# A change to a kernel

A Trainium2 kernel in Tile. Each change is traced through the code before it is run; then its result is given, and at the end why.

## The inputs

From the reference program:

~~~python
D_MODEL = 1024
BATCH = 1
SEQ = 1024
DEPTH = 1
CTX_LEN = 256
GRID_W = 64
GLA_HEADS = 4
GLA_DK = 128
GLA_DV = 256
GLA_KW = GLA_HEADS * GLA_DK
GLA_VW = GLA_HEADS * GLA_DV
GATE_RANK = 16
GATE_NORM = 16.0
CHUNK = 64
ROPE_BASE = 10000.0
POOL_WINDOWS = (2, 4, 8, 16)
POOL_GROUPS = 4
POOL_W = D_MODEL
POOL_GW = POOL_W // POOL_GROUPS
EPS = 1e-6
IN_SPLITS = (GLA_KW, GLA_KW, GLA_VW, GLA_VW, GATE_RANK, GATE_RANK, POOL_W, POOL_W, D_MODEL, D_MODEL)
D_IN = 2 * GLA_KW + 2 * GLA_VW + 2 * GATE_RANK + 2 * POOL_W + 2 * D_MODEL
kernel_name = "hybrid_gla_pool_prefix_dit"
_drawn_inputs = setup_inputs
def setup_inputs(seed: int = 0) -> dict:
    key = jax.random.key(seed)
    ks = jax.random.split(key, 24)
    f32 = jnp.float32
    nrm = lambda k, s, sc: jax.random.normal(k, s, f32) * sc
    return {
        "x": nrm(ks[0], (BATCH, SEQ, D_MODEL), 1.0),
        "c": nrm(ks[1], (BATCH, D_MODEL), 1.0),
        "ctx": nrm(ks[2], (BATCH, CTX_LEN, D_MODEL), 1.0),
        "c_ctx": nrm(ks[3], (D_MODEL,), 1.0),
        "w_mod": nrm(ks[4], (DEPTH, D_MODEL, 3 * D_MODEL), D_MODEL ** -0.5),
        "b_mod": nrm(ks[5], (DEPTH, 3 * D_MODEL), 0.01),
        "norm_g": 1.0 + nrm(ks[6], (DEPTH, D_MODEL), 0.1),
        "w_in": nrm(ks[7], (DEPTH, D_MODEL, D_IN), D_MODEL ** -0.5),
        "w_gate_up_f": nrm(ks[8], (DEPTH, GATE_RANK, GLA_KW), GATE_RANK ** -0.5),
        "b_gate_f": jax.random.uniform(ks[9], (DEPTH, GLA_KW), f32, 1.0, 5.0),
        "w_gate_up_b": nrm(ks[10], (DEPTH, GATE_RANK, GLA_KW), GATE_RANK ** -0.5),
        "b_gate_b": jax.random.uniform(ks[11], (DEPTH, GLA_KW), f32, 1.0, 5.0),
        "gla_norm_g": 1.0 + nrm(ks[12], (DEPTH, GLA_DV), 0.1),
        "w_pool": nrm(ks[13], (DEPTH, POOL_GROUPS, POOL_GW, POOL_GW), POOL_GW ** -0.5),
        "pool_scale": 1.0 + nrm(ks[14], (DEPTH, POOL_W), 0.1),
        "w_branch_a": nrm(ks[15], (DEPTH, GLA_VW, D_MODEL), GLA_VW ** -0.5),
        "w_branch_b": nrm(ks[16], (DEPTH, POOL_W, D_MODEL), POOL_W ** -0.5),
        "w_out": nrm(ks[17], (DEPTH, D_MODEL, D_MODEL), D_MODEL ** -0.5),
        "final_norm_g": 1.0 + nrm(ks[18], (D_MODEL,), 0.1),
    }
def setup_inputs(seed=0):
    import zlib
    import numpy as np
    out = dict(_drawn_inputs(seed))
    spreads = {}
    factors = {'b_mod': 4.914}
    for name, (base, spread) in spreads.items():
        noise = np.random.default_rng([zlib.crc32(name.encode()), seed]).standard_normal(out[name].shape)
        drawn = base * np.exp(spread * noise) if base else spread * noise
        out[name] = __import__('jax').numpy.asarray(drawn.astype(out[name].dtype))
    for name, factor in factors.items():
        out[name] = (out[name] * factor).astype(out[name].dtype)
    return out
~~~

## The kernel

This version passes the check below.

~~~python
from contextlib import ExitStack
import numpy as np
import concourse.bass as bass
import concourse.tile as tile
from concourse import mybir
from concourse._compat import with_exitstack
F32 = mybir.dt.float32
F32R = mybir.dt.float32r
U8 = mybir.dt.uint8
AF = mybir.ActivationFunctionType
ALU = mybir.AluOpType
P = 128
D = 1024
KT = D // P
L = 1024
LC = 256
NH = 4
HALF = 512
CPH = HALF // P
INV_NORM = 1.0 / 16.0
EPS = 1e-6
LEVELS = (64, 32, 16, 8, 4, 2, 1)
WINDOWS = (2, 4, 8, 16)
PAD = 8
O_Q, O_K, O_V, O_ZA, O_LR, O_UB, O_ZB, O_GA, O_GB = 0, 512, 1024, 2048, 3072, 3104, 4128, 5152, 6176
R_C, R_CC, R_BSH, R_BSC, R_NG, R_PS, R_BF, R_BB, R_GG, N_ROWS = 0, 8, 16, 24, 32, 40, 48, 52, 56, 58
C_ID, C_ONE, C_M, C_CNT, N_CONST = 0, 128, 256, 258, 284
BUFS = dict(h=32, wr=2, wh=4, wl=4, z=2, t8=1, lr=4, s2=8, sw=2, v=8, qk=8, bx=2, A=2, kt=2, S=6, S0=4, on=1,
            tb=4, dec=4, r2=4)
BANKS = dict(pj=3, sc=2, o=1, st=1, tr=1)
@with_exitstack
def hybrid_kernel(ctx: ExitStack, tc: tile.TileContext, x, ctx_in, rows, w_mod, b_gate_row,
                  w_in, w_up_f, w_up_b, w_pool, w_a, w_b, w_out, fin_g, consts, masks, rope, out):
    nc = tc.nc
    sb = ctx.enter_context(tc.tile_pool(name="sb", bufs=1))
    ps = ctx.enter_context(tc.tile_pool(name="ps", bufs=1, space=bass.MemoryType.PSUM))
    dr = ctx.enter_context(tc.tile_pool(name="dr", bufs=1, space=bass.MemoryType.DRAM))
    n_tiles = [0]
    def T(tag, shape, dt=F32):
        n_tiles[0] += 1
        return sb.tile(shape, dt, name=f"{tag}_{n_tiles[0]}", tag=tag, bufs=BUFS[tag])
    def PT(tag):
        n_tiles[0] += 1
        return ps.tile([P, HALF], F32, name=f"p{tag}_{n_tiles[0]}", tag=tag, bufs=BANKS[tag])
    def const(name, shape, dt=F32):
        return sb.tile(shape, dt, name=name)
    def act(out, in_, func=AF.Copy, **kw):
        return nc.scalar.activation(out, in_, func, **kw)
    def tt(out, a, b, op):
        return nc.vector.tensor_tensor(out=out, in0=a, in1=b, op=op)
    def ts(out, a, s1, op0, s2=None, op1=None):
        if op1 is None:
            return nc.vector.tensor_scalar(out=out, in0=a, scalar1=s1, scalar2=None, op0=op0)
        return nc.vector.tensor_scalar(out=out, in0=a, scalar1=s1, scalar2=s2, op0=op0, op1=op1)
    def stt(out, a, s, b, op0, op1):
        return nc.vector.scalar_tensor_tensor(out=out, in0=a, scalar=s, in1=b, op0=op0, op1=op1)
    def mm(out, lhsT, rhs, start, stop):
        return nc.tensor.matmul(out, lhsT=lhsT, rhs=rhs, start=start, stop=stop)
    def load(out, in_):
        return nc.sync.dma_start(out=out, in_=in_)
    def split(hi, lo, src):
        act(hi, src)
        tt(lo, src, hi.bitcast(F32), ALU.subtract)
    def chunks(ap, n=P):
        return ap.rearrange("p (c n) -> p c n", n=n)
    cst = const("cst", [P, N_CONST])
    load(cst, consts)
    ident = cst[:, C_ID:C_ID + P]
    ones = cst[:, C_ONE:C_ONE + P]
    m_lo = cst[:, C_M:C_M + 1]
    m_sgn = cst[:, C_M + 1:C_M + 2]
    rows_sb = T("on", [N_ROWS, P])
    load(rows_sb, rows)
    cols = const("cols", [P, N_ROWS])
    pcol = PT("tr")
    nc.tensor.transpose(pcol[:, :N_ROWS], rows_sb, ident[:N_ROWS, :N_ROWS])
    silc = const("silc", [P, KT, 2])
    act(silc.rearrange("p k s -> p s k"), chunks(pcol[:, R_C:R_C + 16], KT), AF.Silu)
    act(cols, pcol[:, :N_ROWS])
    b1 = const("b1", [P, KT])
    ts(b1, cols[:, R_BSC:R_BSC + KT], 1.0, ALU.add)
    mhalf = const("mhalf", [P, 1])
    nc.vector.memset(mhalf, -0.5)
    msk = const("msk", [P, len(LEVELS), P], U8)
    pow_in = const("pow_in", [P, 10])
    rstd0 = const("rstd0", [P, 10])
    ssq = const("ssq", [P, 10, 2])
    junk = T("A", [P, HALF])
    xs = [None] * 10
    def load_x(t, tags):
        src = ctx_in[t * P:(t + 1) * P] if t < 2 else x[(t - 2) * P:(t - 1) * P]
        xs[t] = [T(tags[dh], [P, HALF]) for dh in range(2)]
        for dh in range(2):
            load(xs[t][dh], src[:, dh * HALF:(dh + 1) * HALF])
    def normalise(t):
        for dh in range(2):
            act(junk, xs[t][dh], AF.Square, accum_out=ssq[:, t, dh:dh + 1])
        tt(pow_in[:, t:t + 1], ssq[:, t, 0:1], ssq[:, t, 1:2], ALU.add)
        ts(pow_in[:, t:t + 1], pow_in[:, t:t + 1], 1.0 / D, ALU.mult, EPS, ALU.add)
        nc.gpsimd.tensor_tensor(out=rstd0[:, t:t + 1], in0=pow_in[:, t:t + 1], in1=mhalf, op=ALU.pow)
        for dh in range(2):
            ts(xs[t][dh], xs[t][dh], rstd0[:, t:t + 1], ALU.mult)
    def load_half(g):
        for t in range(4):
            load_x(2 + g * 4 + t, [("v", "qk")[g]] * 2)
        for t in range(4):
            normalise(2 + g * 4 + t)
    def low_rank_weights():
        wraw = T("wr", [P, KT, 32])
        load(wraw, w_in[:, O_LR:O_LR + 32].rearrange("(k p) n -> p k n", p=P))
        wlh, wll = T("wh", [P, KT, 32], F32R), T("wl", [P, KT, 32], F32R)
        split(wlh, wll, wraw)
        wlr = T("z", [P, KT, 2, 2, 2, 16], F32R)
        for d in range(2):
            for part, srcw in enumerate((wlh, wll)):
                for rep in range(2):
                    act(wlr[:, :, d, part, rep, :], srcw[:, :, d * 16:(d + 1) * 16].bitcast(F32))
        wup = T("wr", [P, HALF])
        for rep in range(4):
            load(wup[rep * 16:(rep + 1) * 16], w_up_f)
            load(wup[64 + rep * 16:64 + (rep + 1) * 16], w_up_b)
        wup_hi, wup_lo = T("lr", [P, HALF], F32R), T("lr", [P, HALF], F32R)
        split(wup_hi, wup_lo, wup)
        return wlr, wup_hi, wup_lo
    sA = const("sA", [P, KT, 2])
    shA = const("shA", [P, KT, 2])
    pmt = PT("o")
    sil4 = const("sil4", [P, KT, 4])
    nc.gpsimd.memset(sil4, 0.0)
    act(sil4[:, :, 0:2], silc)
    cs4 = const("cs4", [P, KT, 4], F32R)
    split(cs4[:, :, 0:2], cs4[:, :, 2:4], silc)
    for b in range(4):
        s_, half_ = b % 2, b // 2
        c0 = s_ * D + half_ * HALF
        pm = PT("st" if b % 2 else "tr")
        if b == 2:
            wlr, wup_hi, wup_lo = low_rank_weights()
            for t in range(2):
                load_x(t, ["S0", "S0"])
            for t in range(2):
                normalise(t)
        for kt in range(KT):
            w = T("h", [P, HALF])
            load(w, w_mod[kt * P:(kt + 1) * P, c0:c0 + HALF])
            if kt % 2 == 0:
                mm(pm[:4], sil4[:, kt, :], w, kt == 0, kt == KT - 1)
                continue
            hi, lo = T("wh", [P, HALF], F32R), T("wl", [P, HALF], F32R)
            split(hi, lo, w)
            mm(pm[:4], cs4[:, kt, :], hi, kt == 0, False)
            mm(pm[:4], cs4[:, kt, :], lo, False, kt == KT - 1)
        mrow = T("on", [4, HALF])
        act(mrow, pm[:4])
        for i in range(4):
            nc.tensor.transpose(pmt[:, b * 16 + i * 4:b * 16 + i * 4 + 4], mrow[:, i * P:(i + 1) * P], ident[:4, :4])
        mv = chunks(pmt[:, b * 16:b * 16 + 16], 4)
        ks = slice(half_ * 4, half_ * 4 + 4)
        col4 = lambda ap: chunks(ap, 1).to_broadcast([P, 4, 2])
        if s_ == 0:
            tt(shA[:, ks, :], mv[:, :, 2:4], col4(cols[:, R_BSH + half_ * 4:R_BSH + half_ * 4 + 4]), ALU.add)
            tt(shA[:, ks, :], shA[:, ks, :], mv[:, :, 0:2], ALU.add)
        else:
            tt(sA[:, ks, :], mv[:, :, 2:4], col4(b1[:, ks]), ALU.add)
            tt(sA[:, ks, :], sA[:, ks, :], mv[:, :, 0:2], ALU.add)
            tt(sA[:, ks, :], sA[:, ks, :], col4(cols[:, R_NG + half_ * 4:R_NG + half_ * 4 + 4]), ALU.mult)
    def modulate(kt, t0, n, c, ptag):
        pt = PT(ptag)
        for i in range(n // P):
            nc.tensor.transpose(pt[:, i * P:(i + 1) * P],
                                xs[t0 + i][kt // 4][:, (kt % 4) * P:(kt % 4 + 1) * P], ident)
        return pt[:, :n], sA[:, kt, c:c + 1], shA[:, kt, c:c + 1]
    hc = [None] * KT
    for kt in range(KT):
        if kt % 2 == 0:
            hc2 = T("s2", [P, 2, LC])
        hc[kt] = hc2[:, kt % 2, :]
        pt, sc_c, sh_c = modulate(kt, 0, LC, 1, "pj" if kt % 2 else "sc")
        act(hc[kt], pt, AF.Identity, scale=sc_c, bias=sh_c)
    hH = [[None] * KT for _ in range(2)]
    hL = [[None] * KT for _ in range(2)]
    def latent_half(g):
        for kt in range(KT):
            hH[g][kt], hL[g][kt] = T("h", [P, HALF], F32R), T("h", [P, HALF], F32R)
            pt, sc_c, sh_c = modulate(kt, 2 + g * 4, HALF, 0, "sc")
            hf = T("kt", [P, HALF])
            if kt % 2:
                act(hf, pt, AF.Identity, scale=sc_c, bias=sh_c)
                act(hH[g][kt], hf)
            else:
                act(hH[g][kt], pt, AF.Identity, scale=sc_c, bias=sh_c)
                ts(hf, pt, sc_c, ALU.mult, sh_c, ALU.add)
            tt(hL[g][kt], hf, hH[g][kt].bitcast(F32), ALU.subtract)
    def wslot(src, shape, col_scale=None):
        _, nk, n = shape
        per = HALF // n
        parts = []
        with tc.high_priority():
            raw = T("wr", shape)
            load(raw, src)
            if col_scale is not None:
                tt(raw, raw, col_scale.rearrange("p (k n) -> p k n", k=1).to_broadcast(shape), ALU.mult)
            for k0 in range(0, nk, per):
                kn = min(per, nk - k0)
                hi, lo = T("wh", [P, kn, n], F32R), T("wl", [P, kn, n], F32R)
                split(hi, lo, raw[:, k0:k0 + kn, :])
                parts += [(hi[:, i, :], lo[:, i, :]) for i in range(kn)]
        return parts
    def wcols(w, c0, n=P):
        return w[:, c0:c0 + n].rearrange("(k p) n -> p k n", p=P)
    def wquad(w, c0, col_scale=None):
        parts = []
        for kh in range(2):
            src = w[kh * HALF:(kh + 1) * HALF, c0:c0 + 256]
            parts += wslot(src.rearrange("(k p) n -> p k n", p=P), [P, 4, 256], col_scale)
        return parts
    def proj_t(w, rhs_hi, rhs_lo, n):
        pt = PT("pj")
        nk = len(w)
        for k in range(nk):
            whi, wlo = w[k]
            mm(pt[:, :n], whi, rhs_hi[k], k == 0, False)
            mm(pt[:, :n], whi, rhs_lo[k], False, False)
            mm(pt[:, :n], wlo, rhs_hi[k], False, k == nk - 1)
        return pt
    def proj_n(w, lhs_hi, lhs_lo, tok):
        pt = PT("pj")
        for k in range(KT):
            whi, wlo = w[k]
            mm(pt[:, :256], lhs_hi[k][:, tok], whi, k == 0, False)
            mm(pt[:, :256], lhs_hi[k][:, tok], wlo, False, False)
            mm(pt[:, :256], lhs_lo[k][:, tok], whi, False, k == KT - 1)
        return pt
    R = [None] * 3
    def low_rank(seg, rh, rl):
        n = LC if seg == 0 else HALF
        pt = PT("pj")
        for k in range(KT):
            wl_k = wlr[:, k].rearrange("p d a r n -> p (d a r n)")
            if seg == 0:
                mm(pt[:, :n], wl_k.bitcast(F32), rh[k], k == 0, k == KT - 1)
            else:
                mm(pt[:, :n], wl_k, rh[k], k == 0, False)
                mm(pt[:, :n], wl_k, rl[k], False, k == KT - 1)
        hi_t, t_t = T("sw", [P, HALF], F32R), T("sw", [P, HALF])
        act(hi_t[:, :n], pt[:, :n])
        act(t_t[:, :n], pt[:, :n], scale=m_lo)
        R[seg] = T("lr", [P, HALF], F32R)
        stt(R[seg][:, :n], hi_t[:, :n].bitcast(F32), m_sgn, t_t[:, :n], ALU.mult, ALU.add)
    def gate_in(pt, h, d, seg, n):
        rr = R[seg][64 * d:64 * d + 64, :n]
        for i, w in enumerate((wup_hi, wup_lo)):
            mm(pt, w[64 * d:64 * d + 64, h * P:(h + 1) * P], rr, i == 0, i == 1)
        return cols[:, R_BF + 4 * d + h:R_BF + 4 * d + h + 1]
    def scan(out, src, init):
        nc.vector.tensor_tensor_scan(out=out, data0=ones[:, :out.shape[-1]], data1=src, initial=init,
                                     op0=ALU.mult, op1=ALU.add)
    S0 = [None] * NH
    def ctx_gates():
        e = T("t8", [P, NH, 2, LC])
        xm = [T("bx", [P, 2, 2, LC]) for _ in range(2)]
        for h in range(NH):
            pt = PT("o")
            for d in range(2):
                pd = pt[:, d * LC:(d + 1) * LC]
                bcol = gate_in(pd, h, d, 0, LC)
                act(e[:, h, d, :], pd, AF.Abs, bias=bcol)
                ts(xm[h // 2][:, h % 2, d, :], pd, bcol, ALU.add, 0.0, ALU.min)
        act(e, e, AF.Exp, scale=-1.0)
        act(e, e, AF.Ln, bias=1.0)
        for h in range(NH):
            ls = xm[h // 2][:, h % 2]
            tt(ls, ls, e[:, h], ALU.subtract)
            for c in range(2):
                c0, c1 = c * P, (c + 1) * P
                scan(e[:, h, 0, c0:c1], ls[:, 0, c0:c1], e[:, h, 0, c0 - 1:c0] if c else 0.0)
            scan(e[:, h, 1, 1:P], ls[:, 1, 0:P - 1], 0.0)
            scan(e[:, h, 1, P:LC], ls[:, 1, P - 1:LC - 1], e[:, h, 1, P - 1:P])
        nc.gpsimd.memset(e[:, :, 1, 0:1], 0.0)
        return e
    def transpose_k(src, tag):
        pt = PT("tr")
        for i in range(CPH):
            nc.tensor.transpose(pt[:, i * P:(i + 1) * P], src[:, i * P:(i + 1) * P], ident)
        kT = T(tag, [P, CPH, P])
        act(kT, chunks(pt))
        return kT
    def ctx_weights(src, shape):
        n_ctx[0] += 1
        w = T("z" if n_ctx[0] % 3 == 2 else "wr", shape)
        load(w, src)
        return w
    n_ctx = [0]
    def ctx_proj(h):
        wk = ctx_weights(wcols(w_in, O_K + h * P), [P, KT, P])
        pc = PT("pj")
        for k in range(KT):
            mm(pc[:, :LC], wk[:, k, :], hc[k], k == 0, k == KT - 1)
        kc = T("s2", [P, LC])
        act(kc, pc[:, :LC])
        vc = T("S", [P, 2, 256])
        pv = chunks(PT("pj"), 256)
        wv = []
        for kh in range(2):
            src = w_in[kh * HALF:(kh + 1) * HALF, O_V + h * 256:O_V + (h + 1) * 256]
            wv.append(ctx_weights(src.rearrange("(k p) n -> p k n", p=P), [P, 4, 256]))
        for t in range(2):
            for k in range(KT):
                mm(pv[:, t, :], hc[k][:, t * P:(t + 1) * P], wv[k // 4][:, k % 4, :], k == 0, k == KT - 1)
        act(vc, pv)
        return kc, vc
    def ctx_state(h, kc, vc):
        bc, xc = e_ctx[:, h, 0, :], e_ctx[:, h, 1, :]
        kk = T("bx", [P, 2, LC])
        tt(kk[:, 0, :], bc[:, LC - 1:LC].to_broadcast([P, LC]), bc, ALU.subtract)
        act(kk[:, 0, :], kk[:, 0, :], AF.Exp, scale=INV_NORM)
        act(kk[:, 1, :], xc, AF.Exp, scale=INV_NORM)
        tt(kk, kk, kc.rearrange("p (d n) -> p d n", d=1).to_broadcast([P, 2, LC]), ALU.mult)
        kT = transpose_k(kk.rearrange("p d n -> p (d n)"), "on")
        pt = PT("st")
        for d in range(2):
            for c in range(2):
                mm(pt[:, d * 256:(d + 1) * 256], kT[:, d * 2 + c, :], vc[:, c, :], c == 0, c == 1)
        S0[h] = T("S0", [P, 2, 256])
        act(S0[h], chunks(pt, 256))
    def rope_apply(pt, hf, scale):
        q = T("qk", [P, HALF])
        act(q, pt, scale=scale)
        sw = T("sw", [P, HALF])
        for a in range(2):
            for b in range(2):
                o = a * 64 + b * 32
                i = a * 64 + (1 - b) * 32
                load(sw[o:o + 32], q[i:i + 32])
        sl = slice(hf * HALF, (hf + 1) * HALF)
        tt(q, q, cosT[:, sl], ALU.mult)
        tt(sw, sw, sinT[:, sl], ALU.mult)
        tt(q, q, sw, ALU.add)
        return q
    def head_proj(h):
        st = {"q": [None, None], "k": [None, None], "v": []}
        wv = wquad(w_in, O_V + h * 256)
        for t in range(8):
            if t % 2 == 0:
                vt = T("v", [P, 2, 256])
            pt = proj_n(wv, hH[t // CPH], hL[t // CPH], slice((t % CPH) * P, (t % CPH + 1) * P))
            act(vt[:, t % 2, :], pt[:, :256])
            st["v"].append(vt[:, t % 2, :])
        wk = wslot(wcols(w_in, O_K + h * P), [P, KT, P])
        for hf in range(2):
            st["k"][hf] = rope_apply(proj_t(wk, hH[hf], hL[hf], HALF), hf, 1.0)
        wq = wslot(wcols(w_in, O_Q + h * P), [P, KT, P])
        for hf in range(2):
            st["q"][hf] = rope_apply(proj_t(wq, hH[hf], hL[hf], HALF), hf, float(P) ** -0.5)
        return st
    def gates(h):
        e, xm, tb = [None, None], [None, None], [None, None]
        for hf in (1, 0):
            e[hf] = T("bx", [P, 2, HALF])
            xm[hf] = [T("s2", [P, HALF]) for _ in range(2)]
            for d in range(2):
                pt = PT("pj")
                bcol = gate_in(pt, h, d, hf + 1, HALF)
                act(e[hf][:, d, :], pt, AF.Abs, bias=bcol)
                ts(xm[hf][d], pt, bcol, ALU.add, 0.0, ALU.min)
        for hf in (1, 0):
            act(e[hf], e[hf], AF.Exp, scale=-1.0)
        for hf in (1, 0):
            act(e[hf], e[hf], AF.Ln, bias=1.0)
        for hf in (1, 0):
            for d in range(2):
                tt(xm[hf][d], xm[hf][d], e[hf][:, d, :], ALU.subtract)
            bt, xt = e[hf][:, 0, :], e[hf][:, 1, :]
            for c in range(CPH):
                c0, c1 = c * P, (c + 1) * P
                scan(xt[:, c0 + 1:c1], xm[hf][1][:, c0:c1 - 1], 0.0)
                scan(bt[:, c0:c1], xm[hf][0][:, c0:c1], 0.0)
            nc.gpsimd.memset(chunks(xt)[:, :, 0:1], 0.0)
            tb[hf] = T("tb", [P, CPH])
            tt(tb[hf], chunks(xt)[:, :, P - 1], chunks(xm[hf][1])[:, :, P - 1], ALU.add)
        return [t[:, 0, :] for t in e], [t[:, 1, :] for t in e], tb
    def scaled_exp(dst, src, k):
        act(dst, src, AF.Exp, scale=INV_NORM)
        tt(dst, dst, k, ALU.mult)
    def level_scores(hl, li, A, q, k, B, X):
        nb = HALF // (2 * hl)
        Bv, Xv = chunks(B, 2 * hl), chunks(X, 2 * hl)
        bm = Bv[:, :, hl - 1:hl].to_broadcast([P, nb, hl])
        xm = Xv[:, :, hl:hl + 1].to_broadcast([P, nb, hl])
        eq = T("s2", [P, HALF])
        eqv = chunks(eq, 2 * hl)
        tt(eqv[:, :, hl:], Bv[:, :, hl:], bm, ALU.subtract)
        tt(eqv[:, :, :hl], xm, Xv[:, :, :hl], ALU.subtract)
        scaled_exp(eq, eq, q)
        ek = k
        if hl > 1:
            ek = T("s2", [P, HALF])
            ekv = chunks(ek, 2 * hl)
            tt(ekv[:, :, :hl], bm, Bv[:, :, :hl], ALU.subtract)
            tt(ekv[:, :, hl:], Xv[:, :, hl:], xm, ALU.subtract)
            scaled_exp(ek, ek, k)
        pl = PT("sc")
        for c in range(CPH):
            cs = slice(c * P, (c + 1) * P)
            mm(pl[:, cs], ek[:, cs], eq[:, cs], True, True)
        nc.vector.copy_predicated(A, msk[:, li:li + 1, :].to_broadcast([P, CPH, P]), chunks(pl))
    def gla(h, st):
        q, k, v = st["q"], st["k"], st["v"]
        B, X, TB = gates(h)
        wz = [wslot(wcols(w_in, O_ZA + h * 256 + m * P), [P, KT, P]) for m in range(2)]
        ga = [T("z", [P, L + 2 * PAD]) for _ in range(2)]
        for m in range(2):
            for hf in range(2):
                act(ga[m][:, hf * HALF:(hf + 1) * HALF], proj_t(wz[m], hH[hf], hL[hf], HALF))
            act(ga[m][:, :L], ga[m][:, :L], AF.Silu)
        ST = [T("S", [P, 2, 256]) for _ in range(6)]
        slots = [t[:, i, :] for t in ST for i in range(2)]
        Sb = slots[:7] + [S0[h][:, 1, :]]
        Sf = [S0[h][:, 0, :]] + slots[7:11] + slots[:3]
        dec = [None, None]
        for hf in (1, 0):
            dec[hf] = T("dec", [P, 2, CPH])
            act(dec[hf][:, 0, :], chunks(B[hf])[:, :, P - 1], AF.Exp, scale=INV_NORM)
            act(dec[hf][:, 1, :], TB[hf], AF.Exp, scale=INV_NORM)
        for hf in (1, 0):
            kb = T("s2", [P, HALF])
            scaled_exp(kb, X[hf], k[hf])
            kT = transpose_k(kb, "kt")
            for c in range(CPH - 1, -1, -1):
                ch = hf * CPH + c
                if ch == 0:
                    continue
                if c % 2 == 1:
                    pt = chunks(PT("st"), 256)
                mm(pt[:, c % 2, :], kT[:, c, :], v[ch], True, True)
                stt(Sb[ch - 1], Sb[ch], dec[hf][:, 1, c:c + 1], pt[:, c % 2, :], ALU.mult, ALU.add)
        for hf in range(2):
            A = T("A", [P, CPH, P])
            pd = PT("sc")
            for c in range(CPH):
                cs = slice(c * P, (c + 1) * P)
                mm(pd[:, cs], k[hf][:, cs], q[hf][:, cs], True, True)
            stt(A, chunks(pd), 2.0, ident.rearrange("p (c n) -> p c n", c=1).to_broadcast([P, CPH, P]),
                ALU.mult, ALU.mult)
            for li, hl in enumerate(LEVELS):
                level_scores(hl, li, A, q[hf], k[hf], B[hf], X[hf])
            qf = T("s2", [P, HALF])
            scaled_exp(qf, B[hf], q[hf])
            qb = T("s2", [P, HALF])
            tt(chunks(qb), chunks(TB[hf], 1).to_broadcast([P, CPH, P]), chunks(X[hf]), ALU.subtract)
            scaled_exp(qb, qb, q[hf])
            kf = T("s2", [P, HALF])
            tt(chunks(kf), chunks(B[hf])[:, :, P - 1:P].to_broadcast([P, CPH, P]), chunks(B[hf]), ALU.subtract)
            scaled_exp(kf, kf, k[hf])
            kT = transpose_k(kf, "kt")
            for c in range(CPH):
                ch = hf * CPH + c
                if ch == 7:
                    continue
                if c % 2 == 0:
                    pt = chunks(PT("st"), 256)
                mm(pt[:, c % 2, :], kT[:, c, :], v[ch], True, True)
                stt(Sf[ch + 1], Sf[ch], dec[hf][:, 0, c:c + 1], pt[:, c % 2, :], ALU.mult, ALU.add)
            for cp in range(2):
                po = chunks(PT("o"), 256)
                on = T("on", [P, 2, 256])
                r2 = T("r2", [P, 3, 2])
                for j in range(2):
                    c = cp * 2 + j
                    ch = hf * CPH + c
                    cs = slice(c * P, (c + 1) * P)
                    mm(po[:, j, :], A[:, c, :], v[ch], True, False)
                    mm(po[:, j, :], qf[:, cs], Sf[ch], False, False)
                    mm(po[:, j, :], qb[:, cs], Sb[ch], False, True)
                    act(on[:, j, :], po[:, j, :], AF.Square, accum_out=r2[:, 0, j:j + 1])
                ts(r2[:, 1, :], r2[:, 0, :], 1.0 / 256, ALU.mult, EPS, ALU.add)
                nc.gpsimd.tensor_tensor(out=r2[:, 2, :], in0=r2[:, 1, :], in1=mhalf.to_broadcast([P, 2]), op=ALU.pow)
                for j in range(2):
                    act(on[:, j, :], po[:, j, :], scale=r2[:, 2, j:j + 1])
                ptr = PT("tr")
                for m in range(2):
                    for j in range(2):
                        nc.tensor.transpose(ptr[:, m * 256 + j * P:m * 256 + (j + 1) * P],
                                            on[:, j, m * P:(m + 1) * P], ident)
                for m in range(2):
                    ch = hf * CPH + cp * 2
                    gs = ga[m][:, ch * P:(ch + 2) * P]
                    stt(gs, ptr[:, m * 256:(m + 1) * 256], cols[:, R_GG + m:R_GG + m + 1], gs,
                        ALU.mult, ALU.mult)
        for m in range(2):
            load(ga_dram[2 * h + m], ga[m][:, :L])
    low_rank(0, hc, None)
    kv = [ctx_proj(0)]
    load_half(0)
    e_ctx = ctx_gates()
    latent_half(0)
    load_half(1)
    kv.append(ctx_proj(1))
    low_rank(1, hH[0], hL[0])
    latent_half(1)
    ctx_state(0, *kv[0])
    ctx_state(1, *kv[1])
    kv.append(ctx_proj(2))
    low_rank(2, hH[1], hL[1])
    kv.append(ctx_proj(3))
    ctx_state(2, *kv[2])
    ctx_state(3, *kv[3])
    msk_f = T("t8", [P, len(LEVELS), P])
    load(msk_f, masks)
    nc.vector.tensor_copy(msk, msk_f)
    rope_t = T("t8", [P, 2, L])
    load(rope_t, rope)
    cosT, sinT = rope_t[:, 0, :], rope_t[:, 1, :]
    ga_dram = [dr.tile([P, L], F32, name=f"ga{i}") for i in range(2 * NH)]
    st = head_proj(0)
    for h in range(NH):
        gla(h, st)
        if h + 1 < NH:
            st = head_proj(h + 1)
    def pool_gate(g):
        zb = [[None, None], [None, None]]
        for m in range(2):
            wz = wslot(wcols(w_in, O_ZB + g * 256 + m * P), [P, KT, P])
            for hf in range(2):
                zb[m][hf] = T("qk", [P, HALF])
                act(zb[m][hf], proj_t(wz, hH[hf], hL[hf], HALF), AF.Silu)
        return zb
    gb_dram = [dr.tile([P, L], F32, name=f"gb{i}") for i in range(KT)]
    cnt0 = [C_CNT + sum(WINDOWS[:g]) - g for g in range(4)]
    def pool_u(g):
        u = T("t8", [P, 2, L + 2 * PAD])
        nc.gpsimd.memset(u[:, :, :PAD], 0.0)
        nc.gpsimd.memset(u[:, :, PAD + L:], 0.0)
        for m in range(2):
            wu = wslot(wcols(w_in, O_UB + g * 256 + m * P), [P, KT, P])
            for hf in range(2):
                act(u[:, m, PAD + hf * HALF:PAD + (hf + 1) * HALF], proj_t(wu, hH[hf], hL[hf], HALF))
        return u
    def pool_diff(g, u):
        w = WINDOWS[g]
        half = w // 2
        s = [T("z", [P, L + 2 * PAD]) for _ in range(2)]
        a, b = 1, PAD + L + 7
        tt(s[0][:, a:b], u[:, a - 1:b - 1], u[:, a:b], ALU.add)
        cur, step = 0, 1
        while step * 2 < w:
            a, b = a + step, b - step
            tt(s[1 - cur][:, a:b], s[cur][:, a - step:b - step], s[cur][:, a + step:b + step], ALU.add)
            cur, step = 1 - cur, step * 2
        sv = s[cur][:, PAD:PAD + L]
        for c0, n, t0 in ((cnt0[g], half, 0), (cnt0[g] + half, half - 1, L - half + 1)):
            if n:
                tt(sv[:, t0:t0 + n], sv[:, t0:t0 + n], cst[:, c0:c0 + n], ALU.mult)
        stt(sv, sv, 1.0 / w, u[:, PAD:PAD + L], ALU.mult, ALU.subtract)
        res = []
        for hf in range(2):
            res.append((T("s2", [P, HALF], F32R), T("s2", [P, HALF], F32R)))
            split(*res[hf], sv[:, hf * HALF:(hf + 1) * HALF])
        return res
    def pool_mix(g, d, zb):
        wp = wslot(w_pool[g].rearrange("(k p) n -> p k n", p=P), [P, 2, 256])
        for m in range(2):
            kt = 2 * g + m
            wpm = [tuple(t[:, m * P:(m + 1) * P] for t in pair) for pair in wp]
            for hf in range(2):
                pt = proj_t(wpm, [d[i][hf][0] for i in range(2)], [d[i][hf][1] for i in range(2)], HALF)
                z_ = zb[m][hf]
                stt(z_, pt, cols[:, R_PS + kt:R_PS + kt + 1], z_, ALU.mult, ALU.mult)
                load(gb_dram[kt][:, hf * HALF:(hf + 1) * HALF], z_)
    OPS = ("R11", "T2", "T3", "T1", "R21", "T4", "R22")
    t8_row = [None]
    def slot2(tag, dt=F32R):
        if tag == "bx":
            big = T("bx", [P, 2, HALF], dt)
            return big[:, 0, :], big[:, 1, :]
        if tag == "t8":
            if t8_row[0] is None:
                t8_row[0] = T("t8", [P, 2, L + 2 * PAD], dt)
                row = t8_row[0][:, 0, :]
            else:
                row, t8_row[0] = t8_row[0][:, 1, :], None
            return row[:, :HALF], row[:, HALF:L]
        if tag == "z":
            big = T("z", [P, L + 2 * PAD], dt)
            return big[:, :HALF], big[:, HALF:L]
        return T(tag, [P, HALF], dt), T(tag, [P, HALF], dt)
    def half(ap, hf):
        return ap[:, hf * HALF:(hf + 1) * HALF]
    def f(t):
        return t.bitcast(F32)
    def block_operands(o, val):
        def put(n, v):
            if n not in o:
                o[n] = slot2(tags[n])
                split(*o[n], v)
        r11, r12, r22, r21, tags = val
        put("R11", r11)
        tt(r11, r12, r11, ALU.subtract)
        tt(r12, r22, r12, ALU.subtract)
        put("R22", r22)
        tt(r22, r22, r11, ALU.subtract)
        put("R21", r21)
        tt(r21, r21, r22, ALU.subtract)
        for n, v in (("T2", r22), ("T3", r12), ("T1", r11), ("T4", r21)):
            put(n, v)
        return o
    def operands_h(g, tags, temps):
        k0, k1 = 2 * g, 2 * g + 1
        o = {"R11": (hH[0][k0], hL[0][k0]), "R21": (hH[0][k1], hL[0][k1]), "R22": (hH[1][k1], hL[1][k1])}
        val = [T(t, [P, HALF]) for t in temps]
        for v, (hf, kt) in zip(val, ((0, k0), (1, k0), (1, k1), (0, k1))):
            tt(v, f(hH[hf][kt]), f(hL[hf][kt]), ALU.add)
        return block_operands(o, val + [tags])
    def operands_dram(g, src, tags):
        k0, k1 = 2 * g, 2 * g + 1
        val = [T("qk", [P, HALF]) for _ in range(4)]
        for v, (hf, kt) in zip(val, ((0, k0), (1, k0), (1, k1), (0, k1))):
            load(v, half(src[kt], hf))
        return block_operands({}, val + [tags])
    n_pieces = [0]
    def block_weights(w, c0):
        raw = [T("wr", [P, 4, 256]) for _ in range(2)]
        for j in range(2):
            load(raw[j], w[:, c0:c0 + 256].rearrange("(g j p) n -> j p g n", j=2, p=P)[j])
        (l11, l21), (l12, l22) = [(r[:, :, :P], r[:, :, P:]) for r in raw]
        def piece():
            n_pieces[0] += 1
            th, tl = (("wh", "wl"), ("wh", "wl"), ("qk", "qk"))[n_pieces[0] % 3]
            return T(th, [P, 4, P], F32R), T(tl, [P, 4, P], F32R)
        res = {}
        def put(n, v):
            res[n] = piece()
            split(*res[n], v)
        put("L11", l11)
        s1 = T("on", [P, 4, P])
        tt(s1, l21, l22, ALU.add)
        tt(l21, l11, l21, ALU.subtract)
        tt(l11, s1, l11, ALU.subtract)
        put("S2", l11)
        put("S3", l21)
        put("S1", s1)
        put("L12", l12)
        tt(l12, l12, l11, ALU.subtract)
        put("L22", l22)
        put("S4", l12)
        return res
    PRODUCTS = (("L11", "R11"), ("S2", "T2"), ("S3", "T3"), ("S1", "T1"), ("L12", "R21"), ("L22", "T4"), ("S4", "R22"))
    BANK_CYCLE = ("pj", "sc", "pj", "sc", "pj")
    n_banks = [0]
    def block_product(w, c0, ops, outs, post, by_rows=False):
        with tc.high_priority():
            wt = block_weights(w, c0)
        (o11, o12), (o21, o22) = outs
        def part(pt, i, g):
            (a_hi, a_lo), (x_hi, x_lo) = wt[PRODUCTS[i][0]], ops[g][PRODUCTS[i][1]]
            mm(pt, a_hi[:, g, :], x_hi, g == 0, False)
            mm(pt, a_hi[:, g, :], x_lo, False, False)
            mm(pt, a_lo[:, g, :], x_hi, False, g == 3)
        def take(pt, i):
            if i == 0:
                act(o11, pt)
            elif i == 1:
                tt(o12, o11, pt, ALU.add)
            elif i == 2:
                tt(o21, o12, pt, ALU.add)
            elif i == 3:
                tt(o22, o21, pt, ALU.add)
                tt(o12, o12, pt, ALU.add)
                post(1, 1)
            elif i == 4:
                tt(o11, o11, pt, ALU.add)
                post(0, 0)
            elif i == 5:
                tt(o21, o21, pt, ALU.add)
                post(1, 0)
            else:
                tt(o12, o12, pt, ALU.add)
                post(0, 1)
        if by_rows:
            banks = [PT(t) for t in ("pj", "pj", "pj", "sc", "sc", "o", "st")]
            for g in range(4):
                for i in range(7):
                    part(banks[i], i, g)
            for i in range(7):
                take(banks[i], i)
            return
        for i in range(7):
            n_banks[0] += 1
            pt = PT(BANK_CYCLE[n_banks[0] % 5])
            for g in range(4):
                part(pt, i, g)
            take(pt, i)
    h_tags = {"T2": ["v"] * 4, "T3": ["lr", "lr", "S0", "S0"], "T1": ["S", "S", "S", "A"], "T4": ["bx", "bx", "kt", "sw"]}
    h_ops = []
    order = (3, 2, 1, 0)
    zb, u = pool_gate(order[0]), pool_u(order[0])
    for i, g in enumerate(order):
        d = [pool_diff(g, u[:, m, :]) for m in range(2)]
        if i < 3:
            zb_next, u = pool_gate(order[i + 1]), pool_u(order[i + 1])
        pool_mix(g, d, zb)
        zb = zb_next
        h_ops.append(operands_h(i, {n: t[i] for n, t in h_tags.items()}, ("A", "A", "sw", "sw") if i < 3 else ["qk"] * 4))
    def release_order(tags):
        return [tags[n][g] for n in OPS for g in range(4)]
    def op_tags(lists):
        return {n: [lists[g][i] for g in range(4)] for i, n in enumerate(OPS)}
    freed = release_order(dict(h_tags, R11=["h"] * 4, R21=["h"] * 4, R22=["h"] * 4))
    b_tags = op_tags([["h"] * 4 + ["t8"] * 2 + ["z"], freed[:7], freed[7:14], freed[14:21]])
    spare = freed[21:]
    sg_dram = [[dr.tile([P, L], F32, name=f"sg{i}_{m}") for m in range(KT)] for i in range(2)]
    mb_dram = [dr.tile([P, L], F32, name=f"mb{m}") for m in range(KT)]
    def out_tiles():
        return [[T("s2", [P, HALF]) for _ in range(2)] for _ in range(2)]
    gate = T("z", [P, L + 2 * PAD])[:, :D]
    nc.gpsimd.memset(gate, 0.0)
    load(gate[0:1, :], b_gate_row)
    def gate_pair(i, mp):
        outs = out_tiles()
        def post(m, hf):
            act(outs[m][hf], outs[m][hf], AF.Sigmoid)
            load(half(sg_dram[i][2 * mp + m], hf), outs[m][hf])
        block_product(w_in, (O_GB, O_GA)[i] + mp * 256, h_ops, outs, post)
    def gb_operands(g):
        return operands_dram(g, gb_dram, {n: b_tags[n][g] for n in OPS})
    gb_ops = []
    for i in range(2):
        for mp in range(4):
            gate_pair(i, mp)
            if (i, mp) == (1, 1):
                gb_ops.append(gb_operands(0))
            for hf in range(2):
                kt = i * 4 + mp
                wgt = T("qk", [P, HALF])
                load(wgt, half(w_mod[kt * P:(kt + 1) * P, 2 * D:], hf))
                stt(half(gate, hf), wgt, silc[:, kt, 0:1], half(gate, hf), ALU.mult, ALU.add)
    for hf in range(2):
        pt = PT("tr")
        mm(pt, ones, half(gate, hf), True, True)
        act(half(gate, hf), pt)
    gb_ops += [gb_operands(g) for g in range(1, 4)]
    def sig_tiles(i, mp):
        sg = [[T("qk", [P, HALF]) for _ in range(2)] for _ in range(2)]
        for m, hf in ((1, 1), (0, 0), (1, 0), (0, 1)):
            load(sg[m][hf], half(sg_dram[i][2 * mp + m], hf))
        return sg
    def pool_out(mp):
        outs, sg = out_tiles(), sig_tiles(0, mp)
        def post(m, hf):
            tt(outs[m][hf], outs[m][hf], sg[m][hf], ALU.mult)
            load(half(mb_dram[2 * mp + m], hf), outs[m][hf])
        block_product(w_b, mp * 256, gb_ops, outs, post, by_rows=mp == 0)
    for mp in range(4):
        pool_out(mp)
    freed = release_order(b_tags)
    ga_tags, rest = spare + freed[:9], freed[9:]
    mb_tags, rest = rest[:2], rest[2:]
    gaH = [[None] * KT for _ in range(2)]
    gaL = [[None] * KT for _ in range(2)]
    for kt in range(KT):
        for hf in range(2):
            pair = slot2(ga_tags[2 * kt + hf])
            raw = T("qk", [P, HALF])
            load(raw, half(ga_dram[kt], hf))
            split(*pair, raw)
            gaH[hf][kt], gaL[hf][kt] = pair
    merged = []
    for m in range(KT):
        o = [T("s2", [P, HALF]) for _ in range(2)] if m < 4 else slot2(rest.pop(0), F32)
        wy = wslot(wcols(w_a, m * P), [P, KT, P])
        mb = slot2(mb_tags[m % 2], F32)
        for hf in range(2):
            sg = T("qk", [P, HALF])
            load(sg, half(sg_dram[1][m], hf))
            load(mb[hf], half(mb_dram[m], hf))
            tt(o[hf], sg, proj_t(wy, gaH[hf], gaL[hf], HALF), ALU.mult)
            tt(o[hf], o[hf], mb[hf], ALU.add)
        merged.append(o)
    mH = [[None] * KT for _ in range(2)]
    mL = [[None] * KT for _ in range(2)]
    for m in range(KT):
        for hf in range(2):
            mH[hf][m], mL[hf][m] = slot2(ga_tags[2 * m + hf])
            split(mH[hf][m], mL[hf][m], merged[m][hf])
    rest += mb_tags
    y = [slot2(rest.pop(0), F32) for t in range(KT)]
    for t in range(KT):
        for dh in range(2):
            load(y[t][dh], x[t * P:(t + 1) * P, dh * HALF:(dh + 1) * HALF])
    fg = T("z", [P, L + 2 * PAD])[:, :D]
    load(fg, fin_g.partition_broadcast(P))
    yss = const("yss", [P, KT, 4])
    yst = const("yst", [P, KT, 3])
    def finish(t):
        ts(yst[:, t, 1:2], yss[:, t, 3:4], 1.0 / D, ALU.mult, yst[:, t, 0:1], ALU.add)
        nc.gpsimd.tensor_tensor(out=yst[:, t, 2:3], in0=yst[:, t, 1:2], in1=mhalf, op=ALU.pow)
        for dh in range(2):
            act(y[t][dh], y[t][dh], scale=yst[:, t, 2:3])
            load(out[t * P:(t + 1) * P, dh * HALF:(dh + 1) * HALF], y[t][dh])
    for c in range(4):
        cs = slice(c * 256, (c + 1) * 256)
        wo = wquad(w_out, c * 256, gate[:, cs])
        for t in range(KT):
            hf = t // CPH
            pt = proj_n(wo, mH[hf], mL[hf], slice((t % CPH) * P, (t % CPH + 1) * P))
            yv = y[t][c // 2][:, (c % 2) * 256:(c % 2 + 1) * 256]
            tt(yv, yv, pt[:, :256], ALU.add)
            sq = T("s2", [P, 256])
            act(sq, yv, AF.Square, accum_out=yss[:, t, c:c + 1])
            tt(yv, yv, fg[:, cs], ALU.mult)
            if c == 2:
                nc.vector.tensor_reduce(out=yst[:, t, 0:1], in_=yss[:, t, :3], op=ALU.add, axis=mybir.AxisListType.X)
                ts(yst[:, t, 0:1], yst[:, t, 0:1], 1.0 / D, ALU.mult, EPS, ALU.add)
            if c == 3:
                finish(t)
def shape_constants():
    cst = np.zeros((P, N_CONST), np.float32)
    cst[:, C_ID:C_ID + P] = np.eye(P)
    cst[:, C_ONE:C_ONE + P] = 1.0
    lo_row = (np.arange(P) // 16) % 2
    cst[:, C_M] = lo_row
    cst[:, C_M + 1] = 1 - 2 * lo_row
    c0 = C_CNT
    for w in WINDOWS:
        h = w // 2
        cst[:, c0:c0 + h] = w / (np.arange(h) + h)
        t = np.arange(L - h + 1, L)
        cst[:, c0 + h:c0 + w - 1] = w / (L - t + h)
        c0 += w - 1
    i = np.arange(P)
    masks = np.zeros((P, len(LEVELS), P), np.float32)
    for n, h in enumerate(LEVELS):
        same = (i[:, None] // (2 * h)) == (i[None, :] // (2 * h))
        other = (i[:, None] // h) != (i[None, :] // h)
        masks[:, n, :] = same & other
    nf = 32
    freqs = (np.float32(10000.0) ** (-np.arange(nf, dtype=np.float32) / nf)).astype(np.float32)
    t = np.arange(L)
    row, col = (t // 64).astype(np.float32), (t % 64).astype(np.float32)
    rope = np.zeros((P, 2, L), np.float32)
    for a, pos in enumerate((row, col)):
        ang = (pos[None, :] * freqs[:, None]).astype(np.float32)
        for b in range(2):
            sl = slice(a * 64 + b * 32, a * 64 + b * 32 + 32)
            rope[sl, 0] = np.cos(ang)
            rope[sl, 1] = np.sin(ang) * (1 if b else -1)
    return cst, masks, rope
def kernel(**inputs):
    import concourse.bacc as bacc
    from concourse.bass_utils import run_bass_kernel_spmd
    def get(name):
        return np.ascontiguousarray(inputs[name])
    b_mod = get("b_mod")[0]
    rows = np.concatenate([
        get("c").reshape(8, P), get("c_ctx").reshape(8, P), b_mod[:2 * D].reshape(16, P),
        get("norm_g").reshape(8, P), get("pool_scale").reshape(8, P), get("b_gate_f").reshape(4, P),
        get("b_gate_b").reshape(4, P), get("gla_norm_g").reshape(2, P)], axis=0)
    cst, masks, rope = shape_constants()
    arrays = {
        "x": get("x")[0], "ctx": get("ctx")[0], "rows": rows, "w_mod": get("w_mod")[0],
        "b_gate_row": np.ascontiguousarray(b_mod[2 * D:]).reshape(1, D), "w_in": get("w_in")[0],
        "w_up_f": get("w_gate_up_f")[0], "w_up_b": get("w_gate_up_b")[0], "w_pool": get("w_pool")[0],
        "w_a": get("w_branch_a")[0], "w_b": get("w_branch_b")[0], "w_out": get("w_out")[0],
        "fin_g": get("final_norm_g"), "consts": cst, "masks": masks, "rope": rope,
    }
    nc = bacc.Bacc("TRN2", target_bir_lowering=False, num_devices=1)
    args = [nc.dram_tensor(n, a.shape, mybir.dt.from_np(a.dtype), kind="ExternalInput").ap()
            for n, a in arrays.items()]
    args.append(nc.dram_tensor("out", (L, D), F32, kind="ExternalOutput").ap())
    with tile.TileContext(nc) as tc:
        hybrid_kernel(tc, *args)
    r = run_bass_kernel_spmd(nc, [arrays], core_ids=[0])
    return r.results[0]["out"].reshape(1, L, D)
~~~

## The check

Each version is built for the chip and then run in the instruction-level simulator with its race detector on. The run must end, and the outputs must be finite and agree with the reference within bounds. A version can fail by a data race, a semaphore race, a deadlock, NaN or inf, wrong values, a read of memory that it has not written, or a refusal by the build. The simulator fills memory that was never written with NaN and refuses most reads of bytes that still belong to an earlier tile. Tile gives a tile its slot at its first write; tiles of one tag take their slots in the order in which the code first writes them, while other ready work may be reordered; a deadlock over slots is found when the kernel is built. The race detector takes semaphore waits and drains, with what follows from them, as order. Queue order serves between TensorE's matmuls and transposes, except in the row-tile case below; on another engine it does not order a compute instruction's write after an earlier compute instruction's read, whatever the distance. It also counts as data races, when nothing orders them, two engines on one PSUM bank and 32-partition quadrant, reads included; two matmuls from different row tiles of one tiling mode into one bank and quadrant; and two Pool instructions in which different Q7 cores both read or both write the same 16 partitions, the cores being counted from each operand's start partition. A wait on an engine's compute instruction covers its earlier compute instructions. Most reads of SBUF or PSUM bytes last written under another tensor's name are refused, padding included.

## Change 1, to the kernel above

~~~diff
--- before.py
+++ after.py
@@ -525,12 +525,16 @@
                 zb[m][hf] = T("qk", [P, HALF])
                 act(zb[m][hf], proj_t(wz, hH[hf], hL[hf], HALF), AF.Silu)
         return zb
-    gb_dram = [dr.tile([P, L], F32, name=f"gb{i}") for i in range(KT)]
+    OPS = ("R11", "T2", "T3", "T1", "R21", "T4", "R22")
+    gb_dram = [{n: dr.tile([P, HALF], F32, name=f"gb{g}_{n}") for n in OPS} for g in range(4)]
     cnt0 = [C_CNT + sum(WINDOWS[:g]) - g for g in range(4)]
-    def pool_u(g):
+    def pool_pad():
         u = T("t8", [P, 2, L + 2 * PAD])
         nc.gpsimd.memset(u[:, :, :PAD], 0.0)
         nc.gpsimd.memset(u[:, :, PAD + L:], 0.0)
+        return u
+    def pool_u(g):
+        u = pool_pad()
         for m in range(2):
             wu = wslot(wcols(w_in, O_UB + g * 256 + m * P), [P, KT, P])
             for hf in range(2):
@@ -557,6 +561,19 @@
             res.append((T("s2", [P, HALF], F32R), T("s2", [P, HALF], F32R)))
             split(*res[hf], sv[:, hf * HALF:(hf + 1) * HALF])
         return res
+    def block_values(g, r11, r12, r22, r21):
+        dst = gb_dram[g]
+        load(dst["R11"], r11)
+        load(dst["R22"], r22)
+        load(dst["R21"], r21)
+        tt(r11, r12, r11, ALU.subtract)
+        load(dst["T1"], r11)
+        tt(r12, r22, r12, ALU.subtract)
+        load(dst["T3"], r12)
+        tt(r22, r22, r11, ALU.subtract)
+        load(dst["T2"], r22)
+        tt(r21, r21, r22, ALU.subtract)
+        load(dst["T4"], r21)
     def pool_mix(g, d, zb):
         wp = wslot(w_pool[g].rearrange("(k p) n -> p k n", p=P), [P, 2, 256])
         for m in range(2):
@@ -566,8 +583,7 @@
                 pt = proj_t(wpm, [d[i][hf][0] for i in range(2)], [d[i][hf][1] for i in range(2)], HALF)
                 z_ = zb[m][hf]
                 stt(z_, pt, cols[:, R_PS + kt:R_PS + kt + 1], z_, ALU.mult, ALU.mult)
-                load(gb_dram[kt][:, hf * HALF:(hf + 1) * HALF], z_)
-    OPS = ("R11", "T2", "T3", "T1", "R21", "T4", "R22")
+        block_values(g, zb[0][0], zb[0][1], zb[1][1], zb[1][0])
     t8_row = [None]
     def slot2(tag, dt=F32R):
         if tag == "bx":
@@ -611,13 +627,16 @@
         for v, (hf, kt) in zip(val, ((0, k0), (1, k0), (1, k1), (0, k1))):
             tt(v, f(hH[hf][kt]), f(hL[hf][kt]), ALU.add)
         return block_operands(o, val + [tags])
-    def operands_dram(g, src, tags):
-        k0, k1 = 2 * g, 2 * g + 1
-        val = [T("qk", [P, HALF]) for _ in range(4)]
-        for v, (hf, kt) in zip(val, ((0, k0), (1, k0), (1, k1), (0, k1))):
-            load(v, half(src[kt], hf))
-        return block_operands({}, val + [tags])
+    def operands_dram(src, tags):
+        o = {}
+        for n in OPS:
+            raw = T("qk", [P, HALF])
+            load(raw, src[n])
+            o[n] = slot2(tags[n])
+            split(*o[n], raw)
+        return o
     n_pieces = [0]
+    piece_tag = ["h"]
     def block_weights(w, c0):
         raw = [T("wr", [P, 4, 256]) for _ in range(2)]
         for j in range(2):
@@ -625,7 +644,7 @@
         (l11, l21), (l12, l22) = [(r[:, :, :P], r[:, :, P:]) for r in raw]
         def piece():
             n_pieces[0] += 1
-            th, tl = (("wh", "wl"), ("wh", "wl"), ("qk", "qk"))[n_pieces[0] % 3]
+            th, tl = (("wh", "wl"), ("wh", "wl"), (piece_tag[0],) * 2)[n_pieces[0] % 3]
             return T(th, [P, 4, P], F32R), T(tl, [P, 4, P], F32R)
         res = {}
         def put(n, v):
@@ -647,9 +666,11 @@
     PRODUCTS = (("L11", "R11"), ("S2", "T2"), ("S3", "T3"), ("S1", "T1"), ("L12", "R21"), ("L22", "T4"), ("S4", "R22"))
     BANK_CYCLE = ("pj", "sc", "pj", "sc", "pj")
     n_banks = [0]
-    def block_product(w, c0, ops, outs, post, by_rows=False):
+    def block_product(w, c0, ops, outs, post, by_rows=False, pre=None):
         with tc.high_priority():
             wt = block_weights(w, c0)
+        if pre:
+            pre()
         (o11, o12), (o21, o22) = outs
         def part(pt, i, g):
             (a_hi, a_lo), (x_hi, x_lo) = wt[PRODUCTS[i][0]], ops[g][PRODUCTS[i][1]]
@@ -693,14 +714,45 @@
     h_tags = {"T2": ["v"] * 4, "T3": ["lr", "lr", "S0", "S0"], "T1": ["S", "S", "S", "A"], "T4": ["bx", "bx", "kt", "sw"]}
     h_ops = []
     order = (3, 2, 1, 0)
+    def pool_gate_blocks(g, by_rows=False):
+        outs = [[T("qk", [P, HALF]) for _ in range(2)] for _ in range(2)]
+        block_product(w_in, O_ZB + g * 256, h_ops, outs,
+                      lambda m, hf: act(outs[m][hf], outs[m][hf], AF.Silu), by_rows)
+        return outs
+    def pool_u_blocks(g, by_rows=False):
+        u = pool_pad()
+        outs = [[u[:, m, PAD + hf * HALF:PAD + (hf + 1) * HALF] for hf in range(2)] for m in range(2)]
+        block_product(w_in, O_UB + g * 256, h_ops, outs, lambda m, hf: None, by_rows)
+        return u
+    def add_h_ops():
+        k = len(h_ops)
+        h_ops.append(operands_h(k, {n: t[k] for n, t in h_tags.items()},
+                                ("A", "A", "sw", "sw") if k < 3 else ("wh", "wh", "wl", "wl")))
+    def out_tiles(tag="s2"):
+        return [[T(tag, [P, HALF]) for _ in range(2)] for _ in range(2)]
+    sg_dram = [[dr.tile([P, L], F32, name=f"sg{i}_{m}") for m in range(KT)] for i in range(2)]
+    def gate_pair(i, mp, tag="s2"):
+        outs = out_tiles(tag)
+        def post(m, hf):
+            act(outs[m][hf], outs[m][hf], AF.Sigmoid)
+            load(half(sg_dram[i][2 * mp + m], hf), outs[m][hf])
+        block_product(w_in, (O_GB, O_GA)[i] + mp * 256, h_ops, outs, post)
     zb, u = pool_gate(order[0]), pool_u(order[0])
     for i, g in enumerate(order):
         d = [pool_diff(g, u[:, m, :]) for m in range(2)]
-        if i < 3:
-            zb_next, u = pool_gate(order[i + 1]), pool_u(order[i + 1])
+        if i == 0:
+            zb_next = pool_gate(order[1])
+            u = pool_u(order[1])
+        elif i < 3:
+            zb_next, u = pool_gate_blocks(order[i + 1]), pool_u_blocks(order[i + 1])
+        else:
+            gate_pair(0, 0, "h")
         pool_mix(g, d, zb)
+        if i == 0:
+            for k in range(4):
+                add_h_ops()
         zb = zb_next
-        h_ops.append(operands_h(i, {n: t[i] for n, t in h_tags.items()}, ("A", "A", "sw", "sw") if i < 3 else ["qk"] * 4))
+    piece_tag[0] = "qk"
     def release_order(tags):
         return [tags[n][g] for n in OPS for g in range(4)]
     def op_tags(lists):
@@ -708,48 +760,30 @@
     freed = release_order(dict(h_tags, R11=["h"] * 4, R21=["h"] * 4, R22=["h"] * 4))
     b_tags = op_tags([["h"] * 4 + ["t8"] * 2 + ["z"], freed[:7], freed[7:14], freed[14:21]])
     spare = freed[21:]
-    sg_dram = [[dr.tile([P, L], F32, name=f"sg{i}_{m}") for m in range(KT)] for i in range(2)]
     mb_dram = [dr.tile([P, L], F32, name=f"mb{m}") for m in range(KT)]
-    def out_tiles():
-        return [[T("s2", [P, HALF]) for _ in range(2)] for _ in range(2)]
     gate = T("z", [P, L + 2 * PAD])[:, :D]
     nc.gpsimd.memset(gate, 0.0)
     load(gate[0:1, :], b_gate_row)
-    def gate_pair(i, mp):
-        outs = out_tiles()
-        def post(m, hf):
-            act(outs[m][hf], outs[m][hf], AF.Sigmoid)
-            load(half(sg_dram[i][2 * mp + m], hf), outs[m][hf])
-        block_product(w_in, (O_GB, O_GA)[i] + mp * 256, h_ops, outs, post)
     def gb_operands(g):
-        return operands_dram(g, gb_dram, {n: b_tags[n][g] for n in OPS})
+        return operands_dram(gb_dram[g], {n: b_tags[n][g] for n in OPS})
     gb_ops = []
     for i in range(2):
         for mp in range(4):
-            gate_pair(i, mp)
+            if (i, mp) != (0, 0):
+                gate_pair(i, mp)
             if (i, mp) == (1, 1):
                 gb_ops.append(gb_operands(0))
-            for hf in range(2):
-                kt = i * 4 + mp
-                wgt = T("qk", [P, HALF])
-                load(wgt, half(w_mod[kt * P:(kt + 1) * P, 2 * D:], hf))
-                stt(half(gate, hf), wgt, silc[:, kt, 0:1], half(gate, hf), ALU.mult, ALU.add)
-    for hf in range(2):
-        pt = PT("tr")
-        mm(pt, ones, half(gate, hf), True, True)
-        act(half(gate, hf), pt)
     gb_ops += [gb_operands(g) for g in range(1, 4)]
-    def sig_tiles(i, mp):
-        sg = [[T("qk", [P, HALF]) for _ in range(2)] for _ in range(2)]
-        for m, hf in ((1, 1), (0, 0), (1, 0), (0, 1)):
-            load(sg[m][hf], half(sg_dram[i][2 * mp + m], hf))
-        return sg
     def pool_out(mp):
-        outs, sg = out_tiles(), sig_tiles(0, mp)
+        outs, sg = out_tiles(), {}
+        def pre():
+            for m, hf in ((1, 1), (0, 0), (1, 0), (0, 1)):
+                sg[m, hf] = T("qk", [P, HALF])
+                load(sg[m, hf], half(sg_dram[0][2 * mp + m], hf))
         def post(m, hf):
-            tt(outs[m][hf], outs[m][hf], sg[m][hf], ALU.mult)
+            tt(outs[m][hf], outs[m][hf], sg[m, hf], ALU.mult)
             load(half(mb_dram[2 * mp + m], hf), outs[m][hf])
-        block_product(w_b, mp * 256, gb_ops, outs, post, by_rows=mp == 0)
+        block_product(w_b, mp * 256, gb_ops, outs, post, mp == 0, pre)
     for mp in range(4):
         pool_out(mp)
     freed = release_order(b_tags)
@@ -776,6 +810,17 @@
             tt(o[hf], sg, proj_t(wy, gaH[hf], gaL[hf], HALF), ALU.mult)
             tt(o[hf], o[hf], mb[hf], ALU.add)
         merged.append(o)
+        if m < 4:
+            for kt in (2 * m, 2 * m + 1):
+                for hf in range(2):
+                    wgt = T("qk", [P, HALF])
+                    load(wgt, half(w_mod[kt * P:(kt + 1) * P, 2 * D:], hf))
+                    stt(half(gate, hf), wgt, silc[:, kt, 0:1], half(gate, hf), ALU.mult, ALU.add)
+        elif m == 4:
+            for hf in range(2):
+                pt = PT("tr")
+                mm(pt, ones, half(gate, hf), True, True)
+                act(half(gate, hf), pt)
     mH = [[None] * KT for _ in range(2)]
     mL = [[None] * KT for _ in range(2)]
     for m in range(KT):
~~~

### Trace

1. The hunks, in order.
 - `gb_dram` becomes, per group, seven DRAM tiles `[P, HALF]` keyed by `OPS`. `pool_pad` is split out of `pool_u` (tag t8).
 - `block_values` does in-place differences on the `zb` tiles (qk) and stores them; `pool_mix` calls it.
 - `operands_dram` loads seven qk tiles and splits each one.
 - Every third weight piece uses tag h while `piece_tag[0]` is "h", then qk.
 - `block_product` gains `pre`.
 - `pool_gate_blocks`, `pool_u_blocks` and `add_h_ops` are new; `gate_pair(0, 0, "h")` moves into the pool loop.
 - The gate column sum moves into the `merged` loop (qk, bank tr).

2. Are the stored differences the same as those of `block_operands`? The call `block_values(g, zb[0][0], zb[0][1], zb[1][1], zb[1][0])` passes r11, r12, r22, r21, matching the old reads (0,k0), (1,k0), (1,k1), (0,k1). R11, R22 and R21 are stored raw. Then T1=r12−r11, T3=r22−r12, T2=r22−T1, T4=r21−T2, the same formulas. Each in-place `tt` follows a store reading the same tile; Tile tracks that write-after-read and inserts the wait. `gb_operands(g)` reads `gb_dram[g]`, and pool group g covers contraction tiles 2g and 2g+1, so the index agrees. All 28 tiles are written in full by `block_values` before any load, through DRAM tiles that Tile tracks.

3. Are the h-operands complete when the first block product uses them? `add_h_ops` runs four times at i=0, after `pool_mix(3)`. `pool_gate_blocks` first runs at i=1. The direct readers `pool_gate(order[1])` and `pool_u(order[1])` stand before `add_h_ops`. Afterwards only `h_ops` is read, so nothing needs `hH[1][k0]` again.

4. Slots of h: 32 tiles are held. R11, R21 and R22 keep 3·4·2=24; `hH[1][2g]` and `hL[1][2g]` free 8. Pieces counted by `n_pieces % 3 == 2`: block 0 takes j=2,5 (4 tiles); block 1 j=1,4,7 (6); block 2 j=3,6 (4); block 3 j=2,5 (4); block 4, `gate_pair(0,0)`, j=1,4,7 (6) plus four outputs. Could block 4 with ten tiles lock eight slots? The outputs are first written in `take`, after the pieces in code order. o11 and o12 are the 7th and 8th. o21 at product 2 needs a freed slot, and the L11 pair is released by product 0; o22 takes its second slot. Nothing there waits on a later tile. Earlier blocks' pieces depend only on their own products.

5. Slots of qk in the pool loop: `zb` for groups 3 and 2 fill eight at i=0. At i=1 the four outputs of `pool_gate_blocks` are first written after `pool_mix(3)` and its stores, which free four. At i=2 the four come from group 2's `zb`, finished at the end of i=1. At i=3 `gate_pair` uses h, not qk.

6. Slots of s2: two `pool_diff` calls hold 2·2·2=8 until `pool_mix`. Would a block product between them need s2? Its outputs lie in qk, in u, or in h by the tag argument. No s2 tile is requested inside the window.

7. t8 has one slot. `pool_pad` at i=1 writes a new u, which must wait for the readers of the previous u. Those are the `pool_diff` calls placed earlier in the same trip, whose s2 slots depend on the previous `pool_mix`. No cycle arises. The pads are set by memset, and the four `[P, 512]` outputs cover columns 8 to 1031, so every column read was written.

8. Temps of `add_h_ops`: k=0..2 use A, A, sw, sw, freed after each set of splits. k=3 keeps A (T1) and sw (T4), so its temps are wh, wh, wl, wl: two of four slots, released after the splits. The weights of `pool_mix(3)` come before and block 0's pieces after. v, lr, S, S0, bx and kt belonged to `gla`, whose readers are done before this point in code.

9. wh in a block: block 0 has five wh pieces for four slots. The fifth, S4, waits for L11, consumed by product 0; product 6 is last. In `by_rows` (`pool_out(0)`) the block number is now 12: 84+j gives qk at j=2,5 and wh at j=1,3,4,6,7, again with S4 fifth. Its row-0 matmul cannot run until L11 has finished all four rows. Does that lock? The rows of product 0 go to bank `banks[0]` and do not depend on S4, and other ready work may be reordered, so they can proceed. The earlier numbering was block 8, 56+j: qk at j=3,6 and wh at j=1,2,4,5,7, the same count and the same last piece. The situation is not made tighter.

10. qk in `pool_out`: `pre` loads four after the pieces. Block 12: 4 pieces + 4 = 8. Block 13 (91+j: j=1,4,7): 6+4=10; the last two loads wait for L11's pair, freed at product 0. The first two loads serve post(1,1) and post(0,0); the late ones serve products 5 and 6.

11. `gb_operands`: group 0 needs 8 h slots, those of step 4 once block 4's tiles are done, plus t8 and z, free after the pool. Splits follow `OPS` order, which is also the release order. The qk raws of groups 1 to 3 wait on `h_ops` slots freed by the last gate pair, whose qk pieces come earlier in code.

12. Block maths for zb and u: `take` builds o11, o12, o21, o22, and `outs[m][hf]` has columns m on partitions and token half hf, as `proj_t` gave. Post(1,1) after product 3 is safe because o22 is not read again. The u slices and the F32 h outputs have legal shapes.

13. Gate: m=0..3 cover kt 0..7, both halves; m==4 sums through `ones` in bank tr, which is free there. `wquad(w_out, ..., gate[:, cs])` comes later. `gate`, in its z tile, is written at the same place as before, in full by the memset.

14. PSUM: block products use pj and sc, with waits from Tile; every matmul has 128 rows, so no row tiles arise. `by_rows` uses 3+2+1+1 banks, as declared. SBUF sizes per tag do not grow: every h, wh and qk tile is 2048 bytes.

15. Forecast: no fault was found. The riskiest access is the h reuse in `gate_pair(0, 0, "h")`, closed by product 0 releasing L11 before o21 is first written at `elif i == 2`. What remains open is a slot deadlock in an unforeseen scheduling order, or rounding from the block form on zb and u.

Verdict before the run: it passes the check (chance of passing: 86 in 100).

### Result

The version passed the check.

## Why change 1 passed

A near version deadlocked:

~~~text
DeadlockException: Deadlock detected!
Tile wr_1448_7720 (needed by I-7722, InstDMACopy from kernel.py::60) is waiting for a slot of tag 'wr' of pool 'sb' (bufs=2); all of that tag's slots are held by wr_1418_7566, wr_1419_7567.
[cut]
~~~

From that version to this one (the hunks that bear on the fault; 4 others are left out):

~~~diff
--- before.py
+++ after.py
@@ -766,26 +770,19 @@
     for i in range(2):
         for mp in range(4):
-            gate_pair(i, mp)
+            if (i, mp) != (0, 0):
+                gate_pair(i, mp)
             if (i, mp) == (1, 1):
                 gb_ops.append(gb_operands(0))
-            if (i, mp) == (1, 1):
-                gb_ops.append(gb_operands(0))
-            for hf in range(2):
-                kt = i * 4 + mp
-                wgt = T("qk", [P, HALF])
-                load(wgt, half(w_mod[kt * P:(kt + 1) * P, 2 * D:], hf))
-                stt(half(gate, hf), wgt, silc[:, kt, 0:1], half(gate, hf), ALU.mult, ALU.add)
     gb_ops += [gb_operands(g) for g in range(1, 4)]
-    def sig_tiles(i, mp):
-        sg = [[T("qk", [P, HALF]) for _ in range(2)] for _ in range(2)]
-        for m, hf in ((1, 1), (0, 0), (1, 0), (0, 1)):
-            load(sg[m][hf], half(sg_dram[i][2 * mp + m], hf))
-        return sg
     def pool_out(mp):
-        outs, sg = out_tiles(), sig_tiles(0, mp)
+        outs, sg = out_tiles(), {}
+        def pre():
+            for m, hf in ((1, 1), (0, 0), (1, 0), (0, 1)):
+                sg[m, hf] = T("qk", [P, HALF])
+                load(sg[m, hf], half(sg_dram[0][2 * mp + m], hf))
         def post(m, hf):
-            tt(outs[m][hf], outs[m][hf], sg[m][hf], ALU.mult)
+            tt(outs[m][hf], outs[m][hf], sg[m, hf], ALU.mult)
             load(half(mb_dram[2 * mp + m], hf), outs[m][hf])
-        block_product(w_b, mp * 256, gb_ops, outs, post, by_rows=mp == 0)
+        block_product(w_b, mp * 256, gb_ops, outs, post, mp == 0, pre)
     for mp in range(4):
         pool_out(mp)
~~~

The tightest place is `gb_ops.append(gb_operands(0))`, run while gate pairs are still to come. `h_ops` keeps 24 of the 32 h slots, so exactly the 8 that group 0 needs are free. With the one t8 slot and the z slot beside `gate`, all seven raws are split, and the qk slots come back for the weight pieces. One call under `if (i, mp) == (1, 1):` keeps this right.

The near version makes that call twice. The second call's seven raws take 7 of 8 qk slots. Their splits need h, t8 and z slots held by `h_ops`, the first copy and `gate`. `gate_pair(1, 2)` takes its L11 pieces from qk and finds one slot for two.

The message names only wr. Its numbers fit: from wr_1418, 17 weight tiles, 7 banks, 2 `wgt` and 4 outputs make 30, reaching wr_1448. So the holder is a gate pair followed directly by another, likely (1, 2), with (1, 3) waiting. The rule is from the code and the checker: a slot's first writes follow code order. The build stopped, so nothing reaches a chip.

The trace in hindsight. The forecast was right. Steps 4 and 11 decide it: 8 h slots are free and group 0 needs 8. Step 11 did not count its seven qk raws against the gate pairs still to come; that sum holds only because the call is made once.

Step 14 is false twice. "every h, wh and qk tile is 2048 bytes": `T("wh", [P, KT, 32], F32R)` is 1024 bytes. "every matmul has 128 rows": `gate_in` contracts 64 partitions; the block products do have 128. Neither changes the outcome. Step 2's "Each in-place `tt` follows a store reading the same tile" fails for `r12`, which is never stored raw: the earlier reader of that tile is the subtract `tt(r11, r12, r11, ALU.subtract)`, and Tile tracks that read too.

The piece counts of steps 4, 9 and 10 recount correctly. Step 9 leans on other ready work being reordered. The pass settles the doubts about a slot deadlock and about rounding.

To carry over. When operand loads for a later phase are placed among blocks that still run, count the staging slots they hold until their destination slots are free, and check that the remaining blocks' pieces in the same tag can still be written.
